# A change to a kernel

A Trainium2 kernel in raw Bass. Each change is traced through the code before it is run; then its result is given, and at the end why.

## The inputs

From the reference program:

~~~python
D_MODEL = 1024
BATCH = 1
SEQ = 512
DEPTH = 2
DEC_BATCH = 1
DEC_SEQ = 256
PAST_LEN = 128
GRID_W = 64
HEAD_DIM = 64
ROPE_THETA = 10000.0
NORM_EPS = 1e-6
Q_BLOCK = 128
A_Q_HEADS = 4
A_KV_HEADS = 2
CONV_CH = 256
CONV_WIDTH = 31
C_Q_HEADS = 4
C_KV_HEADS = 2
WINDOW = 128
GLA_HEADS = 4
GLA_DK = 64
GLA_DV = 64
GLA_RANK = 16
GLA_TAU = 16.0
GLA_CHUNK = 64
N_BRANCH = 4
BRANCH_W = 256
N_EXPERTS = 16
EXPERT_FF = 1024
EC_CAPACITY = 2
PLE_DIM = 256
A_COLS = (A_Q_HEADS + 2 * A_KV_HEADS) * HEAD_DIM
B_COLS = 2 * CONV_CH
C_COLS = (C_Q_HEADS + 2 * C_KV_HEADS) * HEAD_DIM
D_COLS = GLA_HEADS * (2 * GLA_DK + 2 * GLA_DV) + 2 * GLA_RANK
G_COLS = N_BRANCH * D_MODEL
IN_COLS = A_COLS + B_COLS + C_COLS + D_COLS + G_COLS
kernel_name = 'hybrid_parallel_encoder_ec_moe'
F32 = jnp.float32
~~~

The reference program's inputs, by name, type and shape:

~~~text
x_prompt: float32 [1, 512, 1024]
x_sample: float32 [1, 256, 1024]
p_prompt: float32 [2, 1, 512, 256]
p_sample: float32 [2, 1, 256, 256]
norm_mix: float32 [2, 1024]
w_in: float32 [2, 1024, 6688]
qk_norm: float32 [2, 2, 64]
sink_logit: float32 [2, 4]
conv_dw: float32 [2, 31, 256]
conv_dw_b: float32 [2, 256]
conv_ln_g: float32 [2, 256]
conv_ln_b: float32 [2, 256]
gla_w2: float32 [2, 2, 16, 256]
gla_b2: float32 [2, 2, 256]
gla_norm: float32 [2, 64]
w_branch: float32 [2, 4, 256, 1024]
w_out: float32 [2, 1024, 1024]
norm_ffn: float32 [2, 1024]
w_router: float32 [2, 1024, 16]
w_gate_e: float32 [2, 16, 1024, 1024]
w_up_e: float32 [2, 16, 1024, 1024]
w_down_e: float32 [2, 16, 1024, 1024]
norm_ple: float32 [2, 1024]
w_ple_gate: float32 [2, 1024, 1024]
w_ple_proj: float32 [2, 256, 1024]
norm_final: float32 [1024]
~~~

## The kernel

This version passes the check below. Parts that the changes do not touch are left out, as marked.

~~~python
from contextlib import ExitStack
import concourse.bass as bass
from concourse import mybir
import numpy as np
F32 = mybir.dt.float32
F32R = mybir.dt.float32r
I32 = mybir.dt.int32
U32 = mybir.dt.uint32
ALU = mybir.AluOpType
ACT = mybir.ActivationFunctionType
AX = mybir.AxisListType
DEPTH, D, SEQ, DEC = 2, 1024, 512, 256
TOK = SEQ + DEC
NT = TOK // 128
GROUPS = [(0, SEQ // 128), (SEQ // 128, NT)]
TILE_GROUP = [GROUPS[0]] * (SEQ // 128) + [GROUPS[1]] * (DEC // 128)
KT = D // 128
HD = 64
EPS = 1e-6
UC = 2592
# ... lines 21 to 24 left out
NE, CAPP, CAPS = 16, 2 * SEQ // 16, 2 * DEC // 16
CAP = CAPP + CAPS
# ... lines 27 to 37 left out
S_P = S_E + ES * NE
# ... lines 39 to 41 left out
LAND = [(R_E[j] + ES * NE // RING + (j < 8)) * 16 for j in range(RING)]
RAW, SPLIT = 8, 4
NF, FRAW, FSPLIT = NB * D // 128, 3, 2
F_ROPE, F_Z, F_ATT, F_CONV, F_GLA, F_SCAN, F_GLB, F_TAIL = 0, 5, 7, 16, 18, 24, 25, 31
NTAP = 8
F_UNITS = [n for n in range(44) if n >= 16 or n % 2 == 0]
T_N0, T_G, T_P, T_N1 = 0, 12, 24, 30
# ... lines 49 to 55 stand in the diff
AD_P, ADPL = 12, 24
K_ID = 0
K_WM = 128
K_CUM = K_WM + 384
K_IND = K_CUM + 6 * 128
K_GM = K_IND + 2
# ... lines 62 to 69 stand in the diff
    c[:, K_WM + 256:K_WM + 384] = np.where(i[None, :] <= i[:, None], 0, -1e30)
    same = (i[:, None] // 64) == (i[None, :] // 64)
    j, q = i[:, None], i[None, :]
# ... lines 73 to 77 left out
    for n, m in enumerate(mats):
        c[:, K_CUM + n * 128:K_CUM + (n + 1) * 128] = np.asarray(m, np.float32) / 16
# ... lines 80 to 96 left out
    sp = np.concatenate([-ts, ts], 1)
# ... lines 98 to 100 left out
def build(nc, x_p, x_s, p_p, p_s, norm_mix, w_in, qk_norm, sink, conv_w, conv_b, ln_g, ln_b, gla_w2, gla_b2,
# ... lines 102 to 104 left out
    with ctx:
        def sb(name, shape, dt=F32):
            return ctx.enter_context(nc.sbuf_tensor(name, shape, dt))
        def sem(name):
            return ctx.enter_context(nc.semaphore(name))
        x_d = nc.dram_tensor("x_res", [TOK, D], F32).ap()
# ... lines 111 to 141 left out
        M0 = U0 + (NT * UC * 4 + 31) // 32 * 32
# ... lines 143 to 146 left out
        def at(name, shape, off, dt=F32):
            return nc.alloc_sbuf_tensor_at(name, shape, dt, offset=off)
# ... lines 149 to 153 left out
        rows = at("rows", [128, NT, D], U0)
        gain = at("gain", [128, D], U0 + NT * D * 4)
        pp = at("pp", [128, NT, D], U0 + (NT * D + D) * 4)
        xnb = at("xnb", [128, 2, D], U0 + (2 * NT * D + D) * 4)
# ... lines 158 to 164 left out
        ur = at("ur", [128, NT, UC], U0, F32R)
        ublk = u[:, :, 0:2048].rearrange("p t (b h n) -> p t b h n", h=2, n=256)
        urblk = ur[:, :, 0:2048].rearrange("p t (b h n) -> p t b h n", h=2, n=256)
        gates0 = at("gates0", [128, NB, NT, 128], M0 + 4 * 8192)
        gates = (gates0, u[:, :, 2048:2560].rearrange("p t (i n) -> p i t n", n=128))
        fhi = [at(f"fhi{n}", [128, KT, 128], R0 + (4 + 2 * n) * 4096, F32R) for n in range(FSPLIT)]
        flo = [at(f"flo{n}", [128, KT, 128], R0 + (5 + 2 * n) * 4096, F32R) for n in range(FSPLIT)]
        fout = [raw[3][:, 0:TOK], at("fout1", [128, TOK], M0 + MIX)[:]]
        e_at = [H0 + 4 * 4096, H0 + 2 * KT * TOK * 4]
        def moe(name, shape, dt=F32):
            n = 4
            for v in shape[1:]:
                n *= v
            off = e_at[0]
# ... lines 179 to 189 stand in the diff
        lsm = moe("lsm", [128, NT])
        scores = moe("scores", [64 + NE, DEC])
        upper = moe("upper", [NE, 2, CAPP])
# ... lines 193 to 200 stand in the diff
        top = moe("top", [64 + NE, CAPP])
        topi = moe("topi", [64 + NE, CAPP], U32)
        m_at = [M0]
        def mix(name, shape, dt=F32):
# ... lines 205 to 209 left out
            assert m_at[0] <= M0 + MIX, name
            return at(name, shape, off, dt)
        q01 = mix("q01", [128, 2, TOK], F32R)
        khA = mix("khA", [128, TOK], F32R)
# ... lines 214 to 261 left out
        PS = ctx.enter_context(nc.psum_tensor("PS", [128, 8, 512], F32))
# ... lines 263 to 268 left out
        s_xin = [sem(f"s_xin{i}") for i in range(NT)]
# ... lines 270 to 280 left out
        s_tlo = sem("s_tlo")
        s_acc = sem("s_acc")
        s_ea = sem("s_ea")
# ... lines 284 to 335 left out
        s_ga = sem("s_ga")
        s_sil = sem("s_sil")
        s_hid = sem("s_hid")
# ... lines 339 to 346 stand in the diff
        wg_f = w_gate.rearrange("l e k n -> (l e k) n")
        wu_f = w_up.rearrange("l e k n -> (l e k) n")
        wd_f = w_down.rearrange("l e k n -> (l e k) n")
# ... lines 350 to 357 left out
        def branch_units(n):
            return [k for k, (kind, m) in enumerate(T_UNITS)
                    if (kind == "AB" and m == n) or (kind == "C" and 2 * m + 1 == n)]
        def branch_bank(k):
            kind, m = T_UNITS[k]
            return PS[:, (4, 3, 5)[m] if kind == "D" else 3, :].rearrange("p (k n) -> p k n", n=256)
# ... lines 364 to 368 left out
        def branch_dst(k, part):
            kind, m = T_UNITS[k]
            if kind == "AB":
# ... lines 372 to 383 stand in the diff
            return {F_Z + 1: 2, F_CONV + 1: 4}.get(f, 6)
        def gate_evicted(l, f):
# ... lines 386 to 388 left out
        def wait_alone(eng, sem_, value):
            value = eng.to_reg(value)
            eng.wait_ge(s_cst, 16)
            eng.wait_ge(sem_, value)
        def accumulated(eng, chunks, step_, t):
            if t < NT - 1:
                eng.wait_ge(s_acc, chunks * (NT - 1) + (t + 1))
            else:
                eng.wait_ge(s_used, step_ + (1 + SPLIT))
        @block.sync
        def _(sp):
# ... lines 400 to 406 left out
            def load_x(t, l=0):
# ... lines 408 to 410 left out
                sp.dma_start(rows[:, t, :], src).then_inc(s_xin[t], 16)
            load_x(0)
            sp.dma_start(cst[:, 0:128], consts[:, 0:128]).then_inc(s_id, 16)
            load_x(1)
            for l in range(DEPTH):
                for ck in range(NCH):
# ... lines 417 to 420 left out
                    if l == 0 and ck == 0:
                        sp.dma_start(cst[:, 128:K_N], consts[:, 128:K_N]).then_inc(s_cst, 16)
# ... lines 423 to 482 left out
                def expert(e, s):
                    if s < 16:
                        fetch(s % RING, (wg_f, wu_f)[s // 4 % 2], l * (NE * D) + e * D + s % 4 * 256, 2, s // 8 * 512, 512)
                    else:
                        j = s - 16
                        fetch(s % RING, wd_f, l * (NE * FF) + e * FF + (j // 4 * 512 + j % 2 * 256), 2, j // 2 % 2 * 512, 512)
# ... lines 489 to 498 left out
                store_row(NT - 1)
                for s in range(1, 4):
# ... lines 501 to 506 stand in the diff
                    sp.wait_ge(s_lo, l * SPL + (S_E + s - RING + 1 + RAW))
                    expert(0, s)
                with sp.Fori(0, NE - 1) as e:
# ... lines 510 to 521 stand in the diff
                sp.dma_start(dst, rows[:, t, :]).then_inc(s_yo, 16)
            sp.wait_ge(s_yo, 16 * NT)
        @block.gpsimd
        def _(pool):
            def wait(s, value):
                if isinstance(value, int):
                    pool.wait_ge(s, value)
                else:
                    wait_alone(pool, s, value)
            def load_gain(row):
                pool.dma_start(gain[:], row.broadcast_to([128, D])).then_inc(s_gain, 16)
            def store_x(ed):
                for t in range(NT):
                    wait(s_ed, ed + (t + 1))
                    pool.dma_start(x_d[t * 128:(t + 1) * 128, :], rows[:, t, :]).then_inc(s_xst[t], 16)
            def stored(n):
                for t in range(NT):
                    wait(s_xst[t], n * 16)
# ... lines 540 to 545 left out
            for l in range(DEPTH):
# ... lines 547 to 550 left out
                pool.dma_start(sink_b[:], sink[bass.ds(l, 1), :].broadcast_to([128, 4])).then_inc(s_small, 16)
# ... lines 552 to 555 left out
                pool.dma_start(lng[:], ln_g[bass.ds(l, 1), :].broadcast_to([128, 256])).then_inc(s_small, 16)
                pool.dma_start(lnb[:], ln_b[bass.ds(l, 1), :].broadcast_to([128, 256])).then_inc(s_small, 16)
                pool.dma_start(gng[:], gla_norm[bass.ds(l, 1), :].broadcast_to([128, HD])).then_inc(s_small, 16)
# ... lines 559 to 562 left out
                pool.dma_start(w2b[32:33, :], gla_b2.rearrange("l n c -> l (n c)")[bass.ds(l, 1), :]).then_inc(s_small, 16)
# ... lines 564 to 566 left out
                wait(s_small, l * NSM + NSM)
                wait(s_cst, 16)
                nc.gpsimd.tensor_scalar(gqk[:, 4:6, :], gqk[:, 4:6, :], 8.0, None, ALU.mult)
                nc.gpsimd.tensor_scalar(gng[:], gng[:], 8.0, None, ALU.mult).then_inc(s_smallx, 1)
                wait(s_ea, l * AAPL + 36 + 6)
                for t in range(NT):
# ... lines 573 to 584 left out
                    if t >= 2:
                        wait(s_tC, l * NT + t - 1)
                    nc.gpsimd.tensor_tensor(rC[:, t % 2], twice(c1), twice(c2), ALU.add)
                    pool.drain().then_inc(s_rC, 1)
                wait(s_tA, l * NT + NT)
                wait(s_tC, l * NT + NT)
                nc.gpsimd.memset(zT[:], 0.0).then_inc(s_zpad, 1)
                wait(s_ob, l * NT + NT)
# ... lines 593 to 596 left out
                for g in range(8):
                    G = gates[g % 2]
                    wait(s_gm[0], l * 8 + g + 1)
                    wait(s_gm[1], l * 8 + g + 1)
                    nc.gpsimd.tensor_tensor(G[:, 0], G[:, 0], G[:, 1], ALU.add).then_inc(s_ga1, 1)
                    pool.drain()
                    wait(s_gm[2], l * 8 + g + 1)
                    nc.gpsimd.tensor_tensor(G[:, 0], G[:, 0], G[:, 2], ALU.add).then_inc(s_ga2, 1)
                    pool.drain()
                    wait(s_gm[3], l * 8 + g + 1)
                    nc.gpsimd.tensor_tensor(merged[:, g, :].rearrange("p (t n) -> p t n", n=128), G[:, 0], G[:, 3],
                                            ALU.add).then_inc(s_mg, 1)
                wait(s_mg, l * 8 + 8)
                wait(s_used, l * SPL + (S_O + SPLIT))
                load_gain(norm_ffn[bass.ds(l, 1), :])
                store_x(l * ADPL + 6 + 6)
                wait(s_xn, l * 18 + 12)
                load_gain(norm_ple[bass.ds(l, 1), :])
                nc.gpsimd.memset(scores[:], -1.0).then_inc(s_scz, 1)
                stored(l * 2 + 1)
                for t in range(NT):
                    wait(s_h2[t], l * 16 + 16)
                wait(s_idx, l + 1)
                nc.gpsimd.tensor_copy(idx_g[:], idxT[:, 0:1])
# ... lines 621 to 630 stand in the diff
                                            in_offset=bass.IndirectOffsetOnAxis(ap=idx_g[:, 0:1], axis=0)
                                            ).then_inc(s_ga, 16)
# ... lines 633 to 639 stand in the diff
                    store_x(l * ADPL + AD_P + 6 + 6)
                else:
                    load_gain(norm_final.rearrange("(a d) -> a d", a=1))
        @block.scalar
        def _(act):
            A = nc.scalar.activation
            act.drain().then_inc(s_thi, 2)
            act.drain().then_inc(s_ea, 6)
            act.drain().then_inc(s_fev, 1)
            act.wait_ge(s_eps, 1)
            def hi_part(step, slot, w, landed):
                act.wait_ge(s_raw[slot], landed)
                act.wait_ge(s_used, step + 1)
                A(whi[slot % SPLIT][:, 0:w], raw[slot][:, 0:w], ACT.Copy).then_inc(s_hi, 1)
            def hi(step, j, w, rounds):
                hi_part(step, j % RAW, w, l * LAND[j % RAW] + ((rounds + j // RAW) * 16 + 16))
            def gate_hi(l, f):
                act.wait_ge(s_fraw[f % FRAW], l * (16 * len(range(f % FRAW, NF, FRAW))) + (f // FRAW * 16 + 16))
                act.wait_ge(s_fused, l * NF + f + 1)
                A(fhi[f % FSPLIT][:], raw[f % FRAW][:].rearrange("p (k n) -> p k n", n=128), ACT.Copy).then_inc(s_fhi, 1)
            def gate_out(l, f):
# ... lines 661 to 664 left out
                A(fout[f % 2], PS[:, b:b + 2, :].rearrange("p a n -> p (a n)")[:, 0:TOK], ACT.Copy).then_inc(s_fev, 1)
# ... lines 666 to 672 left out
            def t_hi(j, dst, src):
                act.wait_ge(s_tp, j + 1)
                A(dst, src, ACT.Copy).then_inc(s_thi, 1)
# ... lines 676 to 688 left out
            def u_out(l, ck, t):
# ... lines 690 to 700 left out
                A(u[:, t, ck * CW:(ck + 1) * CW], PS[:, t, 0:CW], ACT.Copy).then_inc(s_ea, 1)
            for t in range(2):
                act.wait_ge(s_xin[t], 16)
# ... lines 704 to 708 left out
            act.wait_ge(s_xin[2], 16)
# ... lines 710 to 713 left out
            act.wait_ge(s_xin[3], 16)
            norm_square(0, T_N0, 3)
            root(3)
            for l in range(DEPTH):
                norm_hi(l, T_N0, 2)
                if l == 0:
                    act.wait_ge(s_xin[4], 16)
# ... lines 721 to 723 left out
                if l == 0:
                    act.wait_ge(s_xin[5], 16)
# ... lines 726 to 815 left out
                for n in range(NT + 1):
                    buf = (E3 if n % 2 == 0 else TT)
                    old = (TT if n % 2 == 0 else E3)
                    if n < NT:
                        act.wait_ge(s_g[0], l * NT + n + 1)
                        A(zlT[0:32, :], PS[0:32, 0, 0:128], ACT.Copy).then_inc(s_g[1], 1)
# ... lines 822 to 865 left out
                for g in range(9):
# ... lines 867 to 871 left out
                    if g >= 1:
                        act.wait_ge(s_mg, l * 8 + g)
                        A(hT[0][:, g - 1, :], merged[:, g - 1, :], ACT.Copy).then_inc(s_mh, 1)
# ... lines 875 to 909 left out
                def p_out(n):
                    p_done(act, l, n)
                    act.wait_ge(s_h2[n % 6], l * 16 + 16)
                    A(pp[:, n % 6, n // 6 * 512:n // 6 * 512 + 512], PS[:, pp_bank(n), :], ACT.Copy).then_inc(s_pp1, 1)
# ... lines 914 to 918 left out
                    p_out(n)
                e_hi(2)
# ... lines 921 to 927 stand in the diff
                        if s in (3, 11):
                            c = s // 8
                            act.wait_ge(s_used, done)
                            A(sil[:, c * 512:(c + 1) * 512], PS[0:CAP, c, :], ACT.Silu).then_inc(s_sil, 1)
                        if s == 11:
# ... lines 933 to 959 stand in the diff
                    accumulated(act, l * CPL + (C_P + c), l * SPL + (S_P + 4 * c + 3), t)
                    if c == 1:
                        act.wait_ge(s_ed, l * ADPL + (AD_P + t + 1) + 6)
                    A(gsig[:, t, :], PS[:, t, :], ACT.Sigmoid).then_inc(s_ea, 1)
# ... lines 964 to 974 left out
                last = l == DEPTH - 1
# ... lines 976 to 1003 left out
        def _(dve):
            V = nc.vector
            dve.drain().then_inc(s_lo, RAW)
            dve.drain().then_inc(s_tlo, 2)
            dve.drain().then_inc(s_ed, 6)
            def lo(step, j, w, slots=RAW):
                dve.wait_ge(s_hi, step + 1)
                V.tensor_tensor(wlo[j % SPLIT][:, 0:w], raw[j % slots][:, 0:w], whi[j % SPLIT][:, 0:w].bitcast(F32),
                                ALU.subtract).then_inc(s_lo, 1)
            def gate_lo(l, f):
                dve.wait_ge(s_fhi, l * NF + f + 1)
                V.tensor_tensor(flo[f % FSPLIT][:], raw[f % FRAW][:].rearrange("p (k n) -> p k n", n=128),
                                fhi[f % FSPLIT][:].bitcast(F32), ALU.subtract).then_inc(s_flo, 1)
            def t_lo(j, dst, src, hi_part):
                dve.wait_ge(s_thi, j + 1 + 2)
                V.tensor_tensor(dst, src, hi_part.bitcast(F32), ALU.subtract).then_inc(s_tlo, 1)
            def tbank(j, n=4, w=128):
                return PS[:, 6 + j % 2, 0:n * w].rearrange("p (k n) -> p k n", n=w)
            def normalise(l3, sq, t, out):
# ... lines 1023 to 1027 left out
                V.scalar_tensor_tensor(out, rows[:, t, :], rs[:, t:t + 1], gain[:], ALU.mult,
                                       ALU.mult).then_inc(s_xn, 1)
# ... lines 1030 to 1055 left out
            for l in range(DEPTH):
# ... lines 1057 to 1061 left out
                for ck in range(NCH):
                    for n in range(4 if ck else 0):
                        lo(l * SPL + ck * 4 + n, (ck % 2) * 4 + n, 2 * CW)
                    if ck == 1:
                        dve.wait_ge(s_ea, l * AAPL + 6 + 6)
# ... lines 1067 to 1073 left out
                    if ck == 3:
                        dve.wait_ge(s_rqk, l + 1)
                        V.reciprocal(rqk[:], rqk[:])
                        for t in range(NT):
                            dve.wait_ge(s_zs, l * NT + t + 1)
                            V.tensor_tensor(u[:, t, UB:UB + 256], u[:, t, UB:UB + 256], u[:, t, UG:UG + 256],
                                            ALU.mult).then_inc(s_zr, 1)
# ... lines 1081 to 1196 left out
                for t in range(NT):
# ... lines 1198 to 1204 left out
                    V.tensor_tensor(zn[:, t % 2, :], zn[:, t % 2, :], lnb[:], ALU.add).then_inc(s_zn, 1)
# ... lines 1206 to 1210 left out
                def od_norm(a, b):
                    V.reciprocal(oss[:, a:b, :], oss[:, a:b, :])
                    dve.drain()
                    V.tensor_tensor(od4[:, a:b], od4[:, a:b], oss[:, a:b, :].unsqueeze(3).broadcast_to([128, b - a, 4, HD]),
                                    ALU.mult).then_inc(s_od, 1)
                dve.wait_ge(s_g[10], l + 1)
                dve.wait_ge(s_az, l + 1)
                for n in range(NT + 1):
                    buf = (E3 if n % 2 == 0 else TT)
                    old = (TT if n % 2 == 0 else E3)
                    if n >= 1:
                        m = n - 1
                        dve.wait_ge(s_g[6], l * NT + m + 1)
                        V.tensor_tensor(old[:, 1, :].rearrange("p (a n) -> p a n", a=2),
                                        u[:, m, KD:KD + 256].unsqueeze(1).broadcast_to([128, 2, 256]),
                                        old[:, 1, :].rearrange("p (a n) -> p a n", a=2), ALU.mult).then_inc(s_g[7], 1)
                    if n < NT:
                        dve.wait_ge(s_g[3], l * NT + n + 1)
                        V.scalar_tensor_tensor(la[:, n, :], PS[:, 1, :], 0.0, buf[:, 0, :], ALU.min,
                                               ALU.subtract).then_inc(s_g[4], 1)
# ... lines 1231 to 1302 left out
                for g in range(9):
                    if g < 8:
                        for i in range(NB):
# ... lines 1306 to 1311 left out
                            V.tensor_tensor(G, G, PS[:, 2 * i:2 * i + 2, :].rearrange("p a n -> p (a n)")[:, 0:TOK]
                                            .rearrange("p (t n) -> p t n", n=128), ALU.mult).then_inc(s_gm[i], 1)
                    lo(l * SPL + (S_G + g + 3), g + 3, 1024)
                    if g >= 1:
                        dve.wait_ge(s_mh, l * 8 + g)
                        V.tensor_tensor(hT[1][:, g - 1, :], merged[:, g - 1, :], hT[0][:, g - 1, :].bitcast(F32),
                                        ALU.subtract).then_inc(s_ml, 1)
                def out_evac(c, t):
                    accumulated(dve, l * CPL + (C_O + c), l * SPL + (S_O + 4 * c + 3), t)
                    if c == 0:
                        dve.wait_ge(s_xin[t], (2 * l + 2) * 16)
                    r = rows[:, t, c * 512:(c + 1) * 512]
                    V.tensor_tensor(r, r, PS[:, t, :], ALU.add).then_inc(s_ed, 1)
                def o_lo(j):
                    lo(l * SPL + (S_O + j), j, 1024 if j < 8 else 512)
# ... lines 1327 to 1333 stand in the diff
                p_lo(l, 1)
                o_lo(6)
                p_lo(l, 2)
# ... lines 1337 to 1356 left out
                V.tensor_tensor(lg[:], pr, bc(lmx[:], NE), ALU.subtract).then_inc(s_lm, 1)
# ... lines 1358 to 1362 left out
                V.tensor_tensor(lg[:], lg[:], bc(lmx[:], NE), ALU.mult).then_inc(s_af, 1)
# ... lines 1364 to 1377 left out
                V.tensor_copy(upper[:, 1, :], top[32:32 + NE, ::-1])
                V.tensor_scalar(upper[:, 0, :], topi[32:32 + NE, ::-1], float(DEC), None, ALU.add)
                V.tensor_copy(lower[:], topi[0:NE, :])
                V.tensor_scalar(pick[:, 0, CAPP:CAP], topi[64:64 + NE, 0:CAPS], float(SEQ), None, ALU.add)
                V.tensor_copy(pick[:, 1, CAPP:CAP], top[64:64 + NE, 0:CAPS])
                dve.drain()
                V.tensor_tensor(first[:], top[0:NE, :], upper[:, 1, :], ALU.is_ge)
                V.tensor_tensor(pick[:, 1, 0:CAPP], top[0:NE, :], upper[:, 1, :], ALU.max)
                V.tensor_copy(pick[:, 0, 0:CAPP], upper[:, 0, :])
                dve.drain()
                V.copy_predicated(pick[:, 0, 0:CAPP], first[:].bitcast(I32), lower[:])
# ... lines 1389 to 1395 stand in the diff
                    lo(l * SPL + (S_E + n), n, 1024, RING)
# ... lines 1397 to 1403 stand in the diff
                            c = s // 8
                            dve.wait_ge(s_used, l * SPL + e * ES + (S_E + s + 1 + SPLIT))
                            dve.wait_ge(s_sil, l * 32 + e * 2 + (c + 1))
                            h = sil[:, c * 512:(c + 1) * 512]
                            V.tensor_tensor(h, h, PS[0:CAP, 2 + c, :], ALU.mult).then_inc(s_hid, 1)
                        if s == 11:
# ... lines 1410 to 1424 stand in the diff
                    dve.wait_ge(s_ea, l * AAPL + (AA_P + 6 * c + t + 1 + 6))
                    if 6 * c + t >= P_DVE:
                        dve.wait_ge(s_pp1, l * P_ACT + 6 * c + t - P_DVE + 1)
                    V.tensor_tensor(gsig[:, t, :], gsig[:, t, :], pp[:, t, c * 512:(c + 1) * 512], ALU.mult)
                    dve.drain()
                    r = rows[:, t, c * 512:(c + 1) * 512]
                    V.tensor_tensor(r, r, gsig[:, t, :], ALU.add).then_inc(s_ed, 1)
# ... lines 1432 to 1440 left out
                last = l == DEPTH - 1
# ... lines 1442 to 1463 left out
        def _(pe):
# ... lines 1465 to 1467 left out
            def transposes(j, b, blocks, free, np_=128, w=128):
                sm_, v = free
                pe.wait_ge(sm_, v)
                for n, x in enumerate(blocks):
                    m = nc.tensor.transpose(PS[:, 6 + b, n * np_:(n + 1) * np_], x, ident[0:np_, 0:np_])
                m.then_inc(s_tp, 1)
            def norm_t(l, n, j0, t, src, plain=False):
                pe.wait_ge(s_xn, l * 18 + (n * 6 + t + 1))
                for c in range(2):
                    j = j0 + 2 * t + c
                    if plain and j - 2 >= j0:
                        free = (s_thi, l * TPL + (j - 1) + 2)
                    else:
                        free = (s_tlo, l * TLL + lo_count(j - 2) + 2)
                    transposes(j, c, [src[:, k * 128:(k + 1) * 128] for k in range(4 * c, 4 * c + 4)], free)
# ... lines 1483 to 1522 left out
            for l in range(DEPTH):
# ... lines 1524 to 1535 left out
                pe.wait_ge(s_ea, l * AAPL + 36 + 6)
# ... lines 1537 to 1564 left out
                for n in range(50):
# ... lines 1566 to 1577 left out
                    if 1 <= n <= 48:
# ... lines 1579 to 1585 left out
                        for k in range(nk):
                            mm = nc.tensor.transpose(PS[:, 2 + m % 2, k * 128:(k + 1) * 128],
                                                     P[:, m % 2, k * 128:(k + 1) * 128], ident)
                        mm.then_inc(s_pt, 1)
                    if n >= 2:
# ... lines 1591 to 1596 left out
                        for k in range(nk):
                            mm = nc.tensor.matmul(PS[:, 4 + (m // 4) % 2, h * HD:(h + 1) * HD],
# ... lines 1599 to 1615 left out
                def branch_transposes(k):
# ... lines 1617 to 1619 left out
                    for h in range(2):
                        for n, x in enumerate(branch_src(k, h)):
                            mm = nc.tensor.transpose(out[:, n, h * 128:(h + 1) * 128], x, ident)
# ... lines 1623 to 1625 left out
                for n in range(NT + 1):
# ... lines 1627 to 1644 left out
                    if n >= 1:
                        for k in range(4):
                            mm = nc.tensor.matmul(PS[:, 0, 128 + 2 * k:130 + 2 * k], la[:, m, k * 128:(k + 1) * 128],
# ... lines 1648 to 1655 left out
                    if n >= 1:
# ... lines 1657 to 1660 left out
                        for c in range(2):
                            cr = slice(64 * c, 64 * c + 64)
                            for d in range(2):
                                for h in range(4):
                                    mm = nc.tensor.matmul(
# ... lines 1666 to 1668 left out
                        mm.then_inc(s_g[8], 1)
# ... lines 1670 to 1674 left out
                for n in range(NT + 1):
                    m = n - 1
                    if n < NT:
# ... lines 1678 to 1681 left out
                        for b, k in ((0, 1), (1, 0)):
                            for d in range(2):
                                mm = nc.tensor.matmul(PS[:, b, d * 256:(d + 1) * 256], cum[3 * d + k],
                                                      la[:, n, d * 256:(d + 1) * 256], start=True, stop=True)
                        mm.then_inc(s_h[0], 1)
# ... lines 1687 to 1689 left out
                    if n >= 1:
# ... lines 1691 to 1694 left out
                        for par in range(2):
                            g = slice(64 * par, 64 * par + 64)
                            for k in range(4):
                                mm = nc.tensor.matmul(PS[:, par, k * 128:(k + 1) * 128],
                                                      TT[g, 1, k * 128:(k + 1) * 128], TT[g, 0, k * 128:(k + 1) * 128],
                                                      start=True, stop=True)
                        mm.then_inc(s_h[6], 1)
# ... lines 1702 to 1705 left out
                    if n >= 1:
# ... lines 1707 to 1712 left out
                        for par in range(2):
                            g = slice(64 * par, 64 * par + 64)
                            for p in range(2):
                                h = 2 * p + par
                                ob = PS[:, (5, 2)[par], p * HD:(p + 1) * HD]
                                for d in range(2):
                                    k = 2 * d + p
                                    mm = nc.tensor.matmul(ob, att[:, par, k * 128:(k + 1) * 128],
                                                          u[:, m, VD + h * HD:VD + (h + 1) * HD],
                                                          start=d == 0, stop=False, skip_group_check=True)
                                for d in range(2):
                                    k = 2 * d + p
                                    for c in range(2):
# ... lines 1726 to 1728 left out
                                        mm = nc.tensor.matmul(
# ... lines 1730 to 1733 left out
                        mm.then_inc(s_h[8], 1)
                    if n < NT:
# ... lines 1736 to 1738 left out
                        for b in (1, 2, 0):
                            if b == 0 and n >= 1:
                                pe.wait_ge(s_h[9], l * NT + n)
                            for k in range(4):
                                mm = nc.tensor.transpose(PS[:, 2 + b, k * 128:(k + 1) * 128],
                                                         E3[:, b, k * 128:(k + 1) * 128], ident)
                        mm.then_inc(s_h[3], 1)
# ... lines 1746 to 1751 left out
                for g in range(8):
                    pe.wait_ge(s_lo, l * SPL + (S_G + g + 1 + RAW))
                    w = [x[g % SPLIT][:].rearrange("p (k n) -> p k n", n=128) for x in (whi, wlo)]
                    for i in range(NB):
                        if g >= 1:
                            pe.wait_ge(s_gm[i], l * 8 + g)
                        elif i < 3:
                            pe.wait_ge(s_tlo, l * TLL + (T_G + (9, 11, 12)[i] + 2))
# ... lines 1760 to 1766 left out
                def p_t(t):
                    transposes(None, t % 2, [prow[:, t, k * 128:(k + 1) * 128] for k in range(2)],
                               (s_tlo, l * TLL + lo_count(T_P + t - 2) + 2))
                def p_product(n):
                    c, t = n // 6, n % 6
                    if n in (0, 6):
                        pe.wait_ge(s_lo, l * SPL + (S_PP + 2 * c + 2 + RAW))
# ... lines 1774 to 1780 stand in the diff
                    for k in range(2):
                        m = product(PS[:, pp_bank(n), :], (oT[0][:, k, s], oT[1][:, k, s]),
                                    (whi[2 * c + k][:, 0:512], wlo[2 * c + k][:, 0:512]), k == 0, k == 1)
# ... lines 1784 to 1790 stand in the diff
                         release)
                def out_tile(t):
                    for j in range(5, 8):
                        out_step(j, [t], t == NT - 1)
                def router(t):
                    pe.wait_ge(s_thi, l * TPL + (T_N1 + 2 * t + 2 + 2))
                    for k in range(KT):
                        mm = nc.tensor.matmul(PS[:, 0, t * NE:(t + 1) * NE], h2t[t % 4][:, k, :],
                                              wr[:, k, :], start=k == 0, stop=k == KT - 1)
                    mm.then_inc(s_rt, 1)
                def norm1_t(t):
                    norm_t(l, 1, T_N1, t, h2b[:, t, :], True)
# ... lines 1803 to 1820 left out
                pe.wait_ge(s_tlo, l * TLL + lo_count(T_P + 5) + 2)
# ... lines 1822 to 1829 left out
                for t in range(NT):
                    b, o = (3, t) if t < 4 else (2, t - 4)
                    mm = nc.tensor.transpose(PS[0:NE, b, o * 128:(o + 1) * 128], lg[:, t, :], ident)
                mm.then_inc(s_aft, 1)
                for n in range(4, 12):
                    p_product(n)
                wait_alone(pe, s_pick, l + 1)
# ... lines 1837 to 1843 stand in the diff
                               (s_thi, l * TPL + (T_E + c - 1 + 2)), CAP)
                def expert_steps(e, s0, n, bank, x, k0, first, last):
                    for j in range(n):
                        pe.wait_ge(s_lo, l * SPL + e * ES + (S_E + s0 + j + 1 + RAW))
                        w = [cols(x_[(s0 + j) % SPLIT], 2, 512) for x_ in (whi, wlo)]
                        for k in range(2):
                            kk = k0 + 2 * j + k
                            m = product(PS[0:CAP, bank, :], (x[0][:, kk, :], x[1][:, kk, :]), (w[0][:, k, :], w[1][:, k, :]),
# ... lines 1852 to 1881 stand in the diff
                    norm_t(l, 2, T_N2, t + 2, xnb[:, t % 2, :])
                norm_t(l, 2, T_N2, 5, xnb[:, 1, :])
                pe.wait_ge(*normed(l, T_N2, 5))
# ... lines 1885 to 1888 left out
                if l < DEPTH - 1:
                    for t in range(2):
                        norm_t(l + 1, 0, T_N0, t, xnb[:, t, :])
# ... lines 1892 to 1919 left out
~~~

## The check

Each version is built for the chip and then run in the instruction-level simulator with its race detector on. The run must end, and the outputs must be finite and agree with the reference within bounds. A version can fail by a data race, a semaphore race, a deadlock, NaN or inf, wrong values, a read of memory that it has not written, or a refusal by the build. The simulator fills memory that was never written with NaN and refuses most reads of bytes that still belong to an earlier tile.

## Change 1, to the kernel above

~~~diff
--- before.py
+++ after.py
@@ -49,7 +49,7 @@
 T_UNITS = [("AB", 0), ("AB", 1), ("C", 0), ("AB", 2), ("AB", 3), ("C", 1), ("AB", 4), ("AB", 5), ("C", 2),
            ("D", 0), ("D", 1), ("D", 2)]
 T_E = T_N1 + 12
-T_N2 = T_E + 4 * NE + 2
+T_N2 = T_E + 4 * NE
 TPL = T_N2 + 12
 C_O, C_P, CPL = 6, 8, 10
 AA_P, AAPL = 36, 48
@@ -62,8 +62,11 @@
 K_RA = K_GM + 512
 K_RC = K_RA + 2 * 4 * HD
 K_N = K_RC + 2 * 4 * HD
+K_TOK = K_N
+K_ALL = K_TOK + TOK
 def shape_constants():
-    c = np.zeros((128, K_N), np.float32)
+    c = np.zeros((128, K_ALL), np.float32)
+    c[:, K_TOK:K_ALL] = np.arange(TOK)
     i = np.arange(128)
     c[:, K_ID:K_ID + 128] = np.eye(128)
     c[:, K_WM:K_WM + 128] = np.where(i[None, :] >= i[:, None], 0, -1e30)
@@ -179,11 +182,17 @@
             e_at[0] = (off + n + 31) // 32 * 32
             assert e_at[0] <= e_at[1]
             return at(name, shape, off, dt)
+        e_xe = e_at[0]
         xe = moe("xe", [CAP, D])
         xeT = [moe(f"xeT{n}", [128, KT, CAP], F32R) for n in range(2)]
+        e_sil = e_at[0]
         sil = moe("sil", [CAP, FF])
         hidT = [moe(f"hidT{n}", [128, KT, CAP], F32R) for n in range(2)]
         ye = moe("ye", [CAP, D])
+        token = moe("token", [CAP, TOK])
+        hot = moe("hot", [CAP, TOK], F32R)
+        yhi = at("yhi", [CAP, D], e_xe, F32R)
+        ylo = at("ylo", [CAP, D], e_sil, F32R)
         e_at[:] = [M0 + 4 * 8192 + NT * 512 * 4, END]
         lg = moe("lg", [128, NT, NE])
         lmx = moe("lmx", [128, NT])
@@ -193,8 +202,9 @@
         lower = moe("lower", [NE, CAPP])
         first = moe("first", [NE, CAPP])
         pick = moe("pick", [NE, 2, CAP])
-        idxT = moe("idxT", [CAP, NE + 1], U32)
+        idxT = moe("idxT", [CAP, NE], U32)
         gateT = moe("gateT", [CAP, NE])
+        idx_l = moe("idx_l", [CAP, 1])
         idx_g = moe("idx_g", [CAP, 1], U32)
         idx_s = moe("idx_s", [CAP, 1], U32)
         e_at[:] = [U0 + (2 * NT * D + 3 * D) * 4, M0]
@@ -339,8 +349,9 @@
         s_y = sem("s_y")
         s_sca = sem("s_sca")
         s_pin = sem("s_pin")
-        s_ppm, s_pp0, s_pp1 = sem("s_ppm"), sem("s_pp0"), sem("s_pp1")
+        s_unit, s_taken, s_pp1 = sem("s_unit"), sem("s_taken"), sem("s_pp1")
         s_yo = sem("s_yo")
+        s_tok = sem("s_tok")
         w_in_f = w_in.rearrange("l k n -> (l k) n")
         w_br_f = w_branch.rearrange("l b k n -> (l b k) n")
         w_out_f = w_out.rearrange("l k n -> (l k) n")
@@ -372,12 +383,13 @@
                 return urblk[:, m, 0:2, part, :]
             return urblk[:, 2 * m:2 * m + 2, 2 if kind == "C" else 3, part, :]
         P_DVE, P_ACT = 3, 9
+        BACK = [(0, 0), (1, 0), (0, 1), (1, 1), (2, 0), (2, 1), (3, 0), (3, 1), (4, 0), (4, 1), (5, 0), (5, 1)]
         def pp_bank(n):
             return (1, 4, 5)[n % 3]
         def p_done(eng, l, n):
             c, t = n // 6, n % 6
             if t < NT - 1:
-                eng.wait_ge(s_ppm, (2 * l + c) * (NT - 1) + t + 1)
+                eng.wait_ge(s_unit, l * 22 + c * (NT - 1) + t + 1)
             else:
                 eng.wait_ge(s_used, l * SPL + S_PP + 2 * c + 2 + SPLIT)
         def gate_bank(f):
@@ -501,6 +513,7 @@
                     sp.wait_ge(s_lo, l * SPL + (S_PP + s + 1 + RAW))
                     expert(0, s)
                 sp.wait_ge(s_rt, l * NT + NT)
+                sp.dma_start(token[:], consts[0:CAP, K_TOK:K_ALL]).then_inc(s_tok, 16)
                 for s in range(4, RAW):
                     expert(0, s)
                 for s in range(RING, ES):
@@ -510,12 +523,12 @@
                     for s in range(ES):
                         sp.wait_ge(s_lo, l * SPL + e * ES + (S_E + ES + s - RING + 1 + RAW))
                         expert(e + 1, s)
+                sp.wait_ge(s_sca, l * 240 + 240)
+                for t in range(NT):
+                    sp.dma_start(rows[:, t, :], x_d[t * 128:(t + 1) * 128, :]).then_inc(s_xin[t], 16)
                 for j in range(8):
                     sp.wait_ge(s_lo, l * SPL + (S_P + j - RING + 1 + RAW))
                     fetch(j, wpg_f, l * D + j % 4 * 256, 2, j // 4 * 512, 512)
-                sp.wait_ge(s_sca, l * 256 + 256)
-                for t in range(NT):
-                    sp.dma_start(rows[:, t, :], x_d[t * 128:(t + 1) * 128, :]).then_inc(s_xin[t], 16)
             for t in range(NT):
                 sp.wait_ge(s_xn, DEPTH * 18 + t + 1)
                 dst = y_p[0, t * 128:(t + 1) * 128, :] if t < 4 else y_s[0, (t - 4) * 128:(t - 3) * 128, :]
@@ -621,10 +634,10 @@
                 pool.drain()
                 pool.indirect_dma_start(out=xe[:], out_offset=None, in_=h2_d,
                                         in_offset=bass.IndirectOffsetOnAxis(ap=idx_g[:, 0:1], axis=0)).then_inc(s_ga, 16)
-                with pool.Fori(0, NE) as e:
+                with pool.Fori(0, NE - 1) as e:
                     nc.gpsimd.tensor_copy(idx_s[:], idxT[:, bass.ds(e, 1)])
                     wait(s_tp, l * TPL + e * 4 + (T_E + 2))
-                    wait(s_ga, l * (17 * 16) + e * 16 + 16)
+                    wait(s_ga, l * (16 * 16) + e * 16 + 16)
                     nc.gpsimd.tensor_copy(idx_g[:], idxT[:, bass.ds(e + 1, 1)])
                     pool.drain()
                     pool.indirect_dma_start(out=xe[:], out_offset=None, in_=h2_d,
@@ -633,7 +646,7 @@
                     wait(s_y, l * 32 + e * 2 + 2)
                     pool.indirect_dma_start(out=x_d, out_offset=bass.IndirectOffsetOnAxis(ap=idx_s[:, 0:1], axis=0),
                                             in_=ye[:], in_offset=None, compute_op=ALU.add).then_inc(s_sca, 16)
-                    wait(s_sca, l * 256 + e * 16 + 16)
+                    wait(s_sca, l * 240 + e * 16 + 16)
                 wait(s_xn, l * 18 + 18)
                 if l < DEPTH - 1:
                     load_gain(norm_mix[l + 1:l + 2, :])
@@ -921,7 +934,7 @@
                 e_hi(3)
                 for c in range(2):
                     t_hi(l * TPL + (T_E + c), xeT[0][:, 4 * c:4 * c + 4, :], tbank(c, 4, CAP))
-                with act.Fori(0, NE) as e:
+                def expert_act(e, last):
                     for s in range(ES):
                         done = l * SPL + e * ES + (S_E + s + 1 + SPLIT)
                         j = l * TPL + e * 4 + (T_E + 2)
@@ -933,27 +946,34 @@
                             t_hi(j, hidT[0][:, 0:4, :], tbank(0, 4, CAP))
                         if s == 17:
                             t_hi(j + 1, hidT[0][:, 4:8, :], tbank(1, 4, CAP))
-                        if s == 19:
+                        if s == 19 and not last:
                             t_hi(j + 2, xeT[0][:, 0:4, :], tbank(0, 4, CAP))
-                        if s == 21:
+                        if s == 21 and not last:
                             t_hi(j + 3, xeT[0][:, 4:8, :], tbank(1, 4, CAP))
                         if s in (21, 23):
                             c = (s - 21) // 2
                             wait_alone(act, s_used, done)
-                            A(ye[:, c * 512:(c + 1) * 512], PS[0:CAP, 4 + c, :], ACT.Copy,
-                              scale=gateT[:, bass.ds(e, 1)]).then_inc(s_y, 1)
+                            if last:
+                                A(yhi[:, c * 512:(c + 1) * 512], PS[0:CAP, 4 + c, :], ACT.Copy,
+                                  scale=gateT[:, NE - 1:NE]).then_inc(s_y, 1)
+                            else:
+                                A(ye[:, c * 512:(c + 1) * 512], PS[0:CAP, 4 + c, :], ACT.Copy,
+                                  scale=gateT[:, bass.ds(e, 1)]).then_inc(s_y, 1)
                         n = (s + 4) % RING
                         hi_part(l * SPL + e * ES + (S_E + s + 4), n, 1024,
                                 l * LAND[n] + e * 32 + (R_E[n] * 16 + 16 + (s + 4) // RING * 16))
+                with act.Fori(0, NE - 1) as e:
+                    expert_act(e, False)
+                expert_act(NE - 1, True)
                 warm(ACT.Sqrt)
                 for t in range(2):
-                    act.wait_ge(s_xin[t], (2 * l + 3) * 16)
+                    act.wait_ge(s_taken, l * 15 + P_DVE + 2 * t + 2)
                     norm_square(l, T_N2, t)
                     root(t)
                 for t in range(NT):
                     norm_hi(l, T_N2, t)
                     if t + 2 < NT:
-                        act.wait_ge(s_xin[t + 2], (2 * l + 3) * 16)
+                        act.wait_ge(s_taken, l * 15 + P_DVE + 2 * t + 6)
                         norm_square(l, T_N2, t + 2)
                         root(t + 2)
                 def gate(c, t):
@@ -1327,7 +1347,7 @@
                 def p_out(n):
                     p_done(dve, l, n)
                     dve.wait_ge(s_h2[n], l * 16 + 16)
-                    V.tensor_copy(pp[:, n, 0:512], PS[:, pp_bank(n), :]).then_inc(s_pp0, 1)
+                    V.tensor_copy(pp[:, n, 0:512], PS[:, pp_bank(n), :]).then_inc(s_taken, 1)
                 o_lo(4)
                 o_lo(5)
                 p_lo(l, 0)
@@ -1389,7 +1409,7 @@
                 dve.drain().then_inc(s_pick, 1)
                 dve.wait_ge(s_pickt, l + 1)
                 V.tensor_copy(idxT[:, 0:NE], PS[0:CAP, 0, 0:NE])
-                V.tensor_copy(idxT[:, NE:NE + 1], PS[0:CAP, 0, 0:1])
+                V.tensor_copy(idx_l[:], PS[0:CAP, 0, NE - 1:NE])
                 V.tensor_copy(gateT[:], PS[0:CAP, 0, NE:2 * NE])
                 dve.drain().then_inc(s_idx, 1)
                 for n in range(4):
@@ -1397,7 +1417,7 @@
                 for c in range(2):
                     k = slice(4 * c, 4 * c + 4)
                     t_lo(l * TPL + (T_E + c), xeT[1][:, k, :], tbank(c, 4, CAP), xeT[0][:, k, :])
-                with dve.Fori(0, NE) as e:
+                def expert_dve(e, last):
                     for s in range(ES):
                         j = l * TPL + e * 4 + (T_E + 2)
                         if s in (7, 15):
@@ -1410,15 +1430,43 @@
                             t_lo(j, hidT[1][:, 0:4, :], tbank(0, 4, CAP), hidT[0][:, 0:4, :])
                         if s == 17:
                             t_lo(j + 1, hidT[1][:, 4:8, :], tbank(1, 4, CAP), hidT[0][:, 4:8, :])
-                        if s == 19:
+                        if s == 19 and not last:
                             t_lo(j + 2, xeT[1][:, 0:4, :], tbank(0, 4, CAP), xeT[0][:, 0:4, :])
-                        if s == 21:
+                        if s == 12 and last:
+                            dve.wait_ge(s_tok, l * 16 + 16)
+                            V.tensor_scalar(hot[:], token[:], idx_l[:, 0:1], None, ALU.is_equal)
+                        if s == 21 and not last:
                             t_lo(j + 3, xeT[1][:, 4:8, :], tbank(1, 4, CAP), xeT[0][:, 4:8, :])
                         lo(l * SPL + e * ES + (S_E + s + 4), s + 4, 1024, RING)
+                with dve.Fori(0, NE - 1) as e:
+                    expert_dve(e, False)
+                expert_dve(NE - 1, True)
+                def y_lo(c):
+                    dve.wait_ge(s_y, l * 32 + 30 + c + 1)
+                    V.scalar_tensor_tensor(ylo[:, c * 512:(c + 1) * 512], PS[0:CAP, 4 + c, :], gateT[:, NE - 1:NE],
+                                           yhi[:, c * 512:(c + 1) * 512].bitcast(F32), ALU.mult, ALU.subtract
+                                           ).then_inc(s_hid, 1)
+                def add_back(n):
+                    t, c = BACK[n]
+                    dve.wait_ge(s_unit, l * 22 + 10 + n + 1)
+                    if c == 0:
+                        dve.wait_ge(s_xin[t], (2 * l + 3) * 16)
+                    r = rows[:, t, c * 512:(c + 1) * 512]
+                    V.tensor_tensor(r, r, PS[:, n % 4, :], ALU.add).then_inc(s_taken, 1)
+                y_lo(0)
+                add_back(0)
+                y_lo(1)
+                for n in range(1, 6):
+                    add_back(n)
                 norm_out(l, 2, 0)
+                add_back(6)
+                add_back(7)
                 norm_out(l, 2, 1)
                 for t in range(NT):
                     norm_lo(l, T_N2, t)
+                    if t < 2:
+                        add_back(8 + 2 * t)
+                        add_back(9 + 2 * t)
                     if t + 2 < NT:
                         norm_out(l, 2, t + 2)
                 def gated(c, t):
@@ -1774,7 +1822,7 @@
                     if n < 3:
                         pe.wait_ge(s_ed, l * ADPL + (6 + pp_bank(n) + 1 + 6))
                     elif n < 3 + P_DVE:
-                        pe.wait_ge(s_pp0, l * P_DVE + n - 3 + 1)
+                        pe.wait_ge(s_taken, l * (P_DVE + 12) + n - 3 + 1)
                     else:
                         pe.wait_ge(s_pp1, l * P_ACT + n - 3 - P_DVE + 1)
                     s = slice(t * 128, (t + 1) * 128)
@@ -1784,7 +1832,7 @@
                         if t == NT - 1:
                             m.then_inc(s_used, 1)
                     if t < NT - 1:
-                        m.then_inc(s_ppm, 1)
+                        m.then_inc(s_unit, 1)
                 def out_step(j, tiles, release):
                     step(l * SPL + (S_O + j), j % 4, 512, 2 * (j % 4), tiles, j % 4 == 0, j % 4 == 3,
                          (lambda t: (s_gm[t // 2], l * 8 + 8)) if j < 4 else (lambda t: (s_ed, l * ADPL + (t + 1 + 6))),
@@ -1837,7 +1885,7 @@
                 for n in range(2):
                     mm = nc.tensor.transpose(PS[0:CAP, 0, n * NE:(n + 1) * NE], pick[:, n, :], ident[0:NE, 0:NE])
                 mm.then_inc(s_pickt, 1)
-                pe.wait_ge(s_ga, l * (17 * 16) + 16)
+                pe.wait_ge(s_ga, l * (16 * 16) + 16)
                 pe.wait_ge(s_idx, l + 1)
                 for c in range(2):
                     transposes(None, c, [xe[:, k * 128:(k + 1) * 128] for k in range(4 * c, 4 * c + 4)],
@@ -1852,30 +1900,50 @@
                                         first and j == 0 and k == 0, last and j == n - 1 and k == 1)
                         m.then_inc(s_used, 1)
                 pe.wait_ge(s_pp1, l * P_ACT + P_ACT)
-                with pe.Fori(0, NE) as e:
+                def expert_pe(e, last):
                     tl = l * TLL + e * 4 + (T_E - 12 + 2 + 2)
                     pe.wait_ge(s_tlo, tl)
                     for c in range(2):
                         expert_steps(e, 8 * c, 4, c, xeT, 0, True, True)
                         if c == 1:
-                            pe.wait_ge(s_hid, l * 32 + e * 2 + 1)
+                            pe.wait_ge(s_hid, l * 34 + e * 2 + 1)
                             transposes(None, 0, [sil[:, k * 128:(k + 1) * 128] for k in range(4)], (s_tlo, tl), CAP)
                         expert_steps(e, 8 * c + 4, 4, 2 + c, xeT, 0, True, True)
                     pe.wait_ge(s_tlo, tl + 1)
                     expert_steps(e, 16, 2, 4, hidT, 0, True, False)
-                    pe.wait_ge(s_hid, l * 32 + e * 2 + 2)
+                    pe.wait_ge(s_hid, l * 34 + e * 2 + 2)
                     transposes(None, 1, [sil[:, k * 128:(k + 1) * 128] for k in range(4, 8)], (s_tlo, tl), CAP)
                     expert_steps(e, 18, 2, 5, hidT, 0, True, False)
-                    pe.wait_ge(s_ga, l * (17 * 16) + e * 16 + 32)
-                    transposes(None, 0, [xe[:, k * 128:(k + 1) * 128] for k in range(4)], (s_tlo, tl + 1), CAP)
+                    if not last:
+                        pe.wait_ge(s_ga, l * (16 * 16) + e * 16 + 32)
+                        transposes(None, 0, [xe[:, k * 128:(k + 1) * 128] for k in range(4)], (s_tlo, tl + 1), CAP)
                     pe.wait_ge(s_tlo, tl + 2)
                     expert_steps(e, 20, 2, 4, hidT, 4, False, True)
-                    transposes(None, 1, [xe[:, k * 128:(k + 1) * 128] for k in range(4, 8)], (s_tlo, tl + 2), CAP)
+                    if not last:
+                        transposes(None, 1, [xe[:, k * 128:(k + 1) * 128] for k in range(4, 8)], (s_tlo, tl + 2), CAP)
                     expert_steps(e, 22, 2, 5, hidT, 4, False, True)
+                with pe.Fori(0, NE - 1) as e:
+                    expert_pe(e, False)
+                expert_pe(NE - 1, True)
+                def back(n):
+                    t, c = BACK[n]
+                    pe.wait_ge(s_hid, l * 34 + 32 + c + 1)
+                    if n >= 4:
+                        pe.wait_ge(s_taken, l * 15 + P_DVE + n - 4 + 1)
+                    for k, y in enumerate((yhi, ylo)):
+                        mm = nc.tensor.matmul(PS[:, n % 4, :], hot[:, t * 128:(t + 1) * 128], y[:, c * 512:(c + 1) * 512],
+                                              start=k == 0, stop=k == 1)
+                    mm.then_inc(s_unit, 1)
                 def g_free(c):
                     return lambda t: (s_ea, l * AAPL + (AA_P + 6 * (c - 1) + t + 1 + 6))
-                for t in range(2):
-                    norm_t(l, 2, T_N2, t, xnb[:, t, :])
+                for n in range(8):
+                    back(n)
+                norm_t(l, 2, T_N2, 0, xnb[:, 0, :])
+                back(8)
+                back(9)
+                norm_t(l, 2, T_N2, 1, xnb[:, 1, :])
+                back(10)
+                back(11)
                 for t in range(3):
                     pe.wait_ge(*normed(l, T_N2, t))
                     chunk(l * SPL + S_P, 512, g_free(0), [t], False)
~~~

### Trace

1. The diff, in order:
- `T_N2 = T_E + 4 * NE`: two transpose slots fewer.
- Constants: `K_TOK`, `K_ALL`, a row of token numbers.
- MoE buffers: `token`, `hot`; `yhi` over `xe`, `ylo` over `sil`.
- `idxT` loses a column; `idx_l` is new.
- Semaphores: `s_ppm`, `s_pp0` become `s_unit`, `s_taken`; `s_tok` is new; `BACK` is added; `p_done` counts 22 per layer.
- sync: token DMA after `s_rt`; row reload before the `S_P` fetches, at `s_sca` 240.
- gpsimd: `Fori(0, NE - 1)`, 16 gathers and 15 scatters per layer.
- scalar: expert 15 peeled and writes `yhi`; norm waits use `s_taken`.
- vector: peeled expert builds `hot`; `y_lo`, `add_back`; `p_out` increments `s_taken`.
- tensor: peeled expert; `s_hid` stride 34; `back(n)` into banks `n % 4`, mixed with `norm_t`.

2. Space. `CAP` = 64 + 32 = 96. The first region runs from H0+16384 to H0+49152, 32768 bytes. Uses: `xe` 4096, `xeT` 2×3072, `sil` 4096, `hidT` 6144, `ye` 4096, making 24576; `token` and `hot` add 3072 each, making 30720. It fits. `yhi` and `ylo` are 4096 each, the sizes of `xe` and `sil`.

3. Transpose count. Two initial ones for `xeT`, four for each of e = 0..14, two for e = 15: 2 + 60 + 2 = 64 = `4 * NE`. ACT and DVE skip s = 19 and 21 when `last`, and PE skips the same two. `TLL` and `lo_count` stand in omitted lines.

4. Gathers and scatters. One gather, then 15 in the loop, gives 256 on `s_ga`, matching `l * (16 * 16)`. PE's last wait is e = 14: 14*16+32 = 256. `idxT[:, e + 1]` peaks at column 15, inside NE. Scatters: 15*16 = 240, matching both waits.

5. Could the sync order deadlock? `sp.wait_ge(s_sca, l * 240 + 240)` precedes fetches that ACT needs in expert 15's `hi_part` for s + 4 ≥ 24. Scatter 14 needs `s_y` at 14*2+2 = 30, made in expert 14 before any of those steps. No cycle. Rows are reloaded only after the completed scatters. The full count of a DMA semaphore means its data has landed, as the Trainium skill's DMA page states.

6. `s_hid`. Per layer 16*2 from the gate product and 2 from `y_lo`, making 34. `back` waits 32 + c + 1. `y_lo(c)` waits `s_y` 30 + c + 1, incremented by the ACT read of bank 4 + c, so ACT and DVE do not meet in that bank and `yhi` is complete. One PSUM input and one SBUF tensor input is legal. ACT writes `yhi` after `s_used` for s = 21 of expert 15; the last PE read of `xe` lies in expert 14. `ylo` replaces `sil` after its final transposes, which precede the `s_used` steps.

7. Operands of `back`: K = 96, M = 128, N = 512 float32r, one bank, with `start` on the high part and `stop` on the low. `hot` compares exact small integers in float32 with `idx_l`; both are written first (`s_tok`, then `V.tensor_copy(idx_l[:]...)` with a drain). A token appears once per expert, so the one-hot sum equals the scatter. Banks 0 and 1 were last read by Silu (`s_sil`, seen by DVE before `s_hid`), and 2 and 3 by DVE itself, so `s_hid` frees all four. For n ≥ 4, `back` waits for add n - 4, the same bank.

8. `s_taken`. `p_out` gives 3 per layer and `add_back` 12, total 15. PE's `l * (P_DVE + 12) + n - 3 + 1` agrees. `s_unit`: 10 products with t < 5 plus 12 backs is 22. These counts hold.

9. Is a row whole when ACT squares it? The order is `BACK = [(0, 0), (1, 0), (0, 1), (1, 1), (2, 0), (2, 1), ...]`. Counting adds after the `P_DVE` base:
- row 0 finishes with index 2, three adds;
- row 1 with index 3, four adds;
- row 2 with index 5, six adds;
- row 5 with index 11, twelve adds.

ACT's waits: t = 0 has `l * 15 + P_DVE + 2 * t + 2`, two adds; t = 1 gives four; in the loop, `P_DVE + 2 * t + 6` for row t + 2 gives six for row 2 and twelve for row 5. Rows 1 to 5 close exactly. Row 0 does not: at two adds only (0,0) and (1,0) are done.

10. Following row 0 in layer 0: the wait is 3 + 2 = 5. DVE raises `s_taken` to 4 after `add_back(0)`, then to 5 after `add_back(1)`. ACT may now start `norm_square(0, T_N2, 0)`. DVE's next instruction is `add_back(2)`, `V.tensor_tensor(r, r, PS[:, 2, :], ALU.add)` with r = `rows[:, 0, 512:1024]`, which raises it only to 6. The body of `norm_square` is left out, but a mean square over D = 1024 must read columns 512 to 1023. Does another printed wait stop ACT? Before it stands only `warm(ACT.Sqrt)`; PE's `back(2)` signals DVE, not ACT. `norm_out` on DVE comes later and cannot delay ACT's square. The read and the write are unordered. On a real run the statistic might also lack expert 15's right half for row 0.

11. A further place: PE issues `norm_t(l, 2, T_N2, 0, ...)` before `back(8)` to `back(11)`. If the normalised transposes go to `hT`, and `hT` fills the H0 region, then k = 6, t = 0 of the high half lies at H0+18432..18944, inside `yhi` (H0+16384..20480). `t_hi` waits only on `s_tp`, so it may write while `back(9)` reads column half 1. Likewise the low half at k = 1 lies at H0+27648, inside `ylo` (H0+26624..30720), read by `back(8)`. The destination and the base of `hT` are in omitted lines, though the region's bound `H0 + 2*KT*TOK*4` matches two such tensors. This is a likely second hazard of the same class.

12. Token DMA: it follows `s_rt` at NT, when the out projection has finished with its operands, and all routers are done. The compare waits for `s_tok`. Nothing fails here.

13. Weighing: counts, space, operands and progress hold. The fault met first is the wait for row 0, short by one add, in layer 0 after the last expert. It lets ACT's square read the half row that `add_back(2)` writes; step 11 adds probable overlap races just after. No earlier hang or build refusal appears. The forecast is that the race detector reports a data race on `rows`.

Verdict before the run: it fails with a data race (chance of passing: 4 in 100).

### Result

The version failed with a data race.

~~~text
RaceCondition: Single-core race (core 0)
WRITE(rows_65) without proper synchronization with prior op READ(rows_65) which is Activation instruction #995, but this WRITE is only synchronized with Activation instructions through #993.
Prior Instruction I-3064 : ACT Activation wait:S[s_taken]>=5 out=[dt.float32@xnb_68_set:[[2048, 128], [1, 1024]], dt.float32@ms_set:[[6, 128], [1, 1]]] in=[dt.float32@rows_65_set:[[6144, 128], [1, 1024]], 0, 0.03125, 0] func=ActivationFunctionType.Square 
Current Instruction I-6331 : DVE TensorTensor wait:S[s_unit]>=13 out=[dt.float32@rows_65_set+512:[[6144, 128], [1, 512]]] in=[dt.float32@rows_65_set+512:[[6144, 128], [1, 512]], dt.float32@PS_set+1024:[[4096, 128], [1, 512]]] op=AluOpType.add  update:S[s_taken]++1
~~~

## Trying a fix

Steps 9 and 10: Activation's wait `s_taken`>=5 covers two adds, and the message's DVE write at `rows` +512 is `add_back(2)`. Row 0 needs three. Step 11's likely overlap needs every `back` before `norm_t`; `norm_lo(0)` likewise likely releases a gate product into bank 0 before `add_back(8)`.

~~~diff
--- before.py
+++ after.py
@@ -968,5 +968,5 @@
                 warm(ACT.Sqrt)
                 for t in range(2):
-                    act.wait_ge(s_taken, l * 15 + P_DVE + 2 * t + 2)
+                    act.wait_ge(s_taken, l * 15 + P_DVE + t + 3)
                     norm_square(l, T_N2, t)
                     root(t)
@@ -1460,12 +1460,9 @@
                     add_back(n)
                 norm_out(l, 2, 0)
-                add_back(6)
-                add_back(7)
+                for n in range(6, 12):
+                    add_back(n)
                 norm_out(l, 2, 1)
                 for t in range(NT):
                     norm_lo(l, T_N2, t)
-                    if t < 2:
-                        add_back(8 + 2 * t)
-                        add_back(9 + 2 * t)
                     if t + 2 < NT:
                         norm_out(l, 2, t + 2)
@@ -1937,12 +1934,8 @@
                 def g_free(c):
                     return lambda t: (s_ea, l * AAPL + (AA_P + 6 * (c - 1) + t + 1 + 6))
-                for n in range(8):
+                for n in range(12):
                     back(n)
-                norm_t(l, 2, T_N2, 0, xnb[:, 0, :])
-                back(8)
-                back(9)
-                norm_t(l, 2, T_N2, 1, xnb[:, 1, :])
-                back(10)
-                back(11)
+                for t in range(2):
+                    norm_t(l, 2, T_N2, t, xnb[:, t, :])
                 for t in range(3):
                     pe.wait_ge(*normed(l, T_N2, t))
~~~

Rows 0 and 1 now wait for three and four adds. All twelve `back` calls precede the transposes, and all adds precede `norm_lo(0)`, so operands and banks are free before reuse. `back(11)` needs only `add_back(7)`, so no cycle appears, and the counts stay 22 and 15. Left-out bodies, such as `lo_count`, and a further race hidden by the first remain the risk. Chance of passing: 77 in 100.

The patched version passed the check.

The patched version passed, which confirms the three-add wait in the simulator; it was not run on a chip. It cures the reported race. The reordering rests on left-out lines, the place of `hT` and the bodies of `norm_lo`, `normed` and `chunk`, and no run tested those hunks alone, so they are not proven. It gives up the interleaving of the last four `back` calls and adds with the row transposes and `norm_lo`.

## Why change 1 failed

The deciding rule is the message's: a write must be ordered with a prior read of the same bytes. Before the change ACT's square waited on `s_xin[t]`, whose full count covers the whole reloaded row, and the expert results were already in `x_d`, so no add to the row stood between reload and square.

A chip can be harmed (not run): the Trainium skill's architecture overview states that engines run in parallel and synchronise only through semaphores, so the mean square can miss expert 15's right half of row 0.

The trace in hindsight. The forecast was right. Steps 9 and 10 decided it, and the message confirms the full-width read that step 10 had inferred from a left-out body. Step 11 is likely, not run by itself, and rests on the omitted `hT`; the patched version issues all twelve `back` calls before the first transpose of the normalised rows.

The trace missed a third hazard, likely and not run by itself: step 7 looks at the earlier users of banks 0 to 3 but not at the next writer. `g_free(0)` asks only an `s_ea` count of 37 + t in layer 0, which says nothing of `add_back(8)`, the last reader of bank 0. The patched version puts that add before `norm_lo` of row 0.

To carry over. When one counter reports pieces of several rows in an interleaved order, list which piece each count completes and check every consumer of a whole row against its last piece. Then check the next writer of each PSUM bank that the added products use.
